# A change to a kernel

A Trainium2 kernel in raw Bass. Each change is traced through the code before it is run; then its result is given, and at the end why.

## The inputs

From the reference program:

~~~python
D_MODEL = 1024
BATCH = 1
SEQ = 256
DEPTH = 1
LRU_WIDTH = D_MODEL // 4
LRU_BLOCKS = 4
LRU_BLOCK_W = LRU_WIDTH // LRU_BLOCKS
LRU_CONV = 4
LRU_C = 8.0
GLA_HEADS = 4
GLA_DV = (D_MODEL // 4) // GLA_HEADS
GLA_DK = GLA_DV // 2
GLA_GATE_RANK = 16
GLA_TAU = 16.0
GLA_CHUNK = 64
MOBA_HEADS = 8
MOBA_DH = (D_MODEL // 2) // MOBA_HEADS
MOBA_BLOCK = 256
MOBA_TOPK = 3
MOBA_Q_CHUNK = 128
REL_BUCKETS = 32
REL_MAX_DIST = 128
D_FF = -(-8 * D_MODEL // (3 * 256)) * 256
GLA_QK_W = GLA_HEADS * GLA_DK
GLA_V_W = GLA_HEADS * GLA_DV
MOBA_W = MOBA_HEADS * MOBA_DH
D_MIX = LRU_WIDTH + GLA_V_W + MOBA_W
IN_SPLITS = (LRU_WIDTH, LRU_WIDTH, GLA_QK_W, GLA_QK_W, GLA_V_W, GLA_GATE_RANK, GLA_V_W, MOBA_W, MOBA_W, MOBA_W)
D_IN = sum(IN_SPLITS)
RMS_EPS = 1e-6
NEG_INF = -1e30
DEPTH_2 = 2
CHUNK = 64
N_A = DEPTH_2 // 2
N_B = DEPTH_2 - N_A
CONV_WIDTH = 3
N_HEADS = 16
HEAD_DIM = D_MODEL // N_HEADS
D_FF_2 = -(-8 * D_MODEL // (3 * 256)) * 256
Q_BLOCK = 128
N_MOD = 6
def setup_inputs(seed=0):
    out = dict(first_inputs(seed))
    for name, value in second_inputs(seed + 1).items():
        if name != "x":
            out[name + "_2"] = value
    return out
def setup_inputs(seed=0):
    import zlib
    import numpy as np
    out = dict(_drawn_inputs(seed))
    spreads = {}
    factors = {'post_mix_norm': 3.05,
     'pre_ffn_norm': 3.246,
     'post_ffn_norm': 4.436,
     'lru_ba': 64.0,
     'lru_bx': 44.181,
     'gla_gate_b': 8.0,
     'gla_norm': 3.808,
     'w_ada_kv_2': 3.003,
     'b_ada_kv_2': 8.0,
     'w_k_2': 4.225,
     'w_f_2': 8.0,
     'b_f_2': 6.888,
     'attn_w_q_2': 4.186}
    for name, (base, spread) in spreads.items():
        noise = np.random.default_rng([zlib.crc32(name.encode()), seed]).standard_normal(out[name].shape)
        drawn = base * np.exp(spread * noise) if base else spread * noise
        out[name] = __import__('jax').numpy.asarray(drawn.astype(out[name].dtype))
    for name, factor in factors.items():
        out[name] = (out[name] * factor).astype(out[name].dtype)
    return out
~~~

## The kernel

This version passes the check below. Parts that the changes do not touch are left out, as marked.

~~~python
import math
import numpy as np
import concourse.bass as bass
from concourse import mybir
from concourse.alu_op_type import AluOpType as ALU
F32 = mybir.dt.float32
F32R = mybir.dt.float32r
BF16 = mybir.dt.bfloat16
ACT = mybir.ActivationFunctionType
AX = mybir.AxisListType
P = 128
S = 256
NT = S // P
D = 1024
KB = D // P
DFF = 2816
COLS = 256
TURNS = DFF // COLS
SLOT = KB * COLS
NRAW, NHL, NADA = 6, 3, 2
AHEAD = 2
RMS_EPS, LN_EPS = 1e-6, 1e-5
# ... lines 23 to 27 left out
CHUNK = 64
FOX_HEADS, DH = 16, 64
class Track:
    def __init__(self, nc, engine, name):
        self.engine, self.sem, self.n = engine, nc.alloc_semaphore(name), 0
# ... lines 33 to 36 left out
    def wait(self, *tokens):
        for token in tokens:
            if token is not None:
                self.engine.wait_ge(*token)
def build(nc, t):
    pe, act, dve, pool, sp = nc.tensor, nc.scalar, nc.vector, nc.gpsimd, nc.sync
    PE, AC, DV, PO = (Track(nc, e, n) for e, n in ((pe, "pe_done"), (act, "act_done"), (dve, "dve_done"), (pool, "pool_done")))
    def sb(name, shape, dt=F32):
        return nc.alloc_sbuf_tensor(name, list(shape), dt)
    raw = sb("raw", [P, NRAW, SLOT])
    hi = sb("hi", [P, NHL, SLOT], F32R)
    lo = sb("lo", [P, NHL, SLOT], F32R)
    ada_raw = sb("ada_raw", [P, NADA, SLOT])
    x_res = sb("x_res", [P, NT, D])
    xs_a = sb("xs_a", [P, KB, 2, S], F32R)
    xs_b = sb("xs_b", [P, KB, 2, S], F32R)
    half = sb("half", [P, 2, 2, S])
    WORK = 11264
    work = sb("work", [P, WORK])
    ident = sb("ident", [P, P])
    ones = sb("ones", [P, P])
    zeros16 = sb("zeros16", [P, 512], BF16)
    cols_a = sb("cols_a", [P, 88])
    cols_b = sb("cols_b", [P, 96])
    cols_c = sb("cols_c", [P, 64])
    folded = sb("folded", [P, 2, 2, KB])
    ada_cols = sb("ada_cols", [P, 14 * KB])
    c_act = sb("c_act", [P, KB])
    small = sb("small", [P, 160])
    ps = nc.alloc_psum_tensor("ps", [P, 8, 512], F32)
    def view(base, at, *shape):
        n = int(np.prod(shape))
        ap = base[:, at:at + n]
        if len(shape) == 2:
            ap = ap.rearrange("p (a b) -> p a b", a=shape[0])
        if len(shape) == 3:
            ap = ap.rearrange("p (a b c) -> p a b c", a=shape[0], b=shape[1])
        return ap
    lent = raw[:, 3:6, :].rearrange("p a n -> p (a n)")
    raw_landed = [nc.alloc_semaphore(f"raw_landed{j}") for j in range(NRAW)]
    s_hi, s_lo, s_used = (nc.alloc_semaphore(n) for n in ("s_hi", "s_lo", "s_used"))
# ... lines 78 to 81 left out
    free = [[] for _ in range(NRAW)]
    next_place = 0
    loaded, split_next, ada_loaded, ada_next, ada_muls = 0, 0, 0, 0, 0
    def load(source, place=None):
        nonlocal loaded, next_place
        if place is None:
            place, next_place = next_place, (next_place + 1) % NRAW
        for token in free[place]:
            sp.wait_ge(*token)
        s = loaded
        loads[place] += 1
        dst = raw[:, place, :].rearrange("p (k n) -> p k n", k=source.shape[1])
        if source.shape[1] * source.shape[2] < SLOT:
            dst = raw[:, place, :].rearrange("p (k n) -> p k n", k=KB)[:, :, 0:source.shape[2]]
        sp.dma_start(dst, source).then_inc(raw_landed[place], 16)
        where[s] = (place, 16 * loads[place])
        free[place] = [(s_lo, s + 1)]
        loaded += 1
# ... lines 100 to 112 left out
    def f_source(w, col, n=COLS):
        return w.rearrange("(k p) n -> p k n", p=P)[:, :, col:col + n]
    def t_source(w, row):
        return w[row:row + 2 * P, :].rearrange("(k p) n -> p k n", p=P)
    def f_matmuls(h, bank, xs, blocks=2, xs_in=None):
# ... lines 118 to 132 left out
        for tb in range(NT):
# ... lines 134 to 145 left out
        for tb in range(NT):
# ... lines 147 to 154 left out
    def gemm(kind, *args):
        nonlocal gemm_next
        s = gemm_next
        gemm_next += 1
        while split_next <= min(s + AHEAD, loaded - 1):
            split()
        pe.wait_ge(s_lo, s + 1)
        kind(s % NHL, *args).then_inc(s_used, 1)
        return (s_used, s + 1)
# ... lines 164 to 167 left out
    def ada_fill():
        nonlocal ada_loaded
        while ada_queue and ada_loaded < ada_next + NADA:
            q = ada_loaded
            if q >= NADA:
                pool.wait_ge(s_ada_used, q - NADA + 1)
            pool.dma_start(ada_raw[:, q % NADA, :].rearrange("p (k n) -> p k n", k=2), ada_queue.pop(0)).then_inc(ada_landed[q % NADA], 16)
            ada_loaded += 1
# ... lines 176 to 195 left out
    def ada_finish(pairs, bank, *after):
        PE.wait((s_ada_mul, ada_muls), *after)
        for n, (chunk, index) in enumerate(pairs):
            for b in range(KB):
                last = pe.matmul(ps[:, bank, n * KB + b:n * KB + b + 1], acc[:, index, b * P:(b + 1) * P], ones[:, 0:1],
                                 start=True, stop=True)
        return pairs, bank, PE(last)
    def ada_columns(summed):
        pairs, bank, token = summed
        DV.wait(token)
        tokens = []
        for n, (chunk, index) in enumerate(pairs):
            kv = row_at["b_ada_kv_2"]
            if chunk < 6:
                bias, at = cols_b[:, 0:48], chunk * KB
            elif chunk < 8:
                bias, at = cols_a[:, kv:kv + 16], (chunk - 6) * KB
            else:
                bias, at = cols_b[:, 48:96], (chunk - 8) * KB
            dst = ada_cols[:, chunk * KB:(chunk + 1) * KB]
            tokens.append(DV(dve.tensor_tensor(dst, ps[:, bank, n * KB:(n + 1) * KB], bias[:, at:at + KB], ALU.add)))
            if chunk in (1, 4, 7, 9, 12):
# ... lines 218 to 229 stand in the diff
        AC.wait(PE(last))
        return AC(act.activation(dst, ps[:, bank:bank + 2, :].rearrange("p a n -> p (a n)"), ACT.Copy))
    small_landed = [nc.alloc_semaphore(f"small_landed{n}") for n in range(12)]
    n_small = [0] * 12
    def small_load(engine, group, dst, src):
        engine.dma_start(dst, src).then_inc(small_landed[group], 16)
        n_small[group] += 16
        return (small_landed[group], n_small[group])
    def as_rows(vector):
        letters = " ".join("abcd"[:len(vector.shape)])
        if len(vector.shape) > 1:
            vector = vector.rearrange(f"{letters} -> ({letters})")
# ... lines 242 to 268 stand in the diff
        token = PO(instruction)
        PO.wait(token)
        return token
    masks = sb("masks", [P, 264])
    gla_mask = masks[:, 0:128]
    head_ones = masks[:, 128:256]
    head_cols = masks[:, 256:260]
    pow_half = masks[:, 260:262]
    serial(pool.memset(ident[:, :], 0.0))
    ident_ok = serial(pool.affine_select(out=ident[:, :], in_=ident[:, :], compare_op=ALU.not_equal, fill=1.0, base=0,
                                         pattern=[[-1, P]], channel_multiplier=1))
    serial(pool.memset(pow_half, -0.5))
    scr = [view(work, 6 * D + n * D, D) for n in range(2)]
    row_gain = [view(work, 8 * D + n * D, D) for n in range(3)]
# ... lines 283 to 294 left out
    def split_into(dst, k, source, ready):
        AC.wait(ready)
        h_ok = AC(act.activation(dst[:, k:k + 2, 0, :], source, ACT.Copy))
        DV.wait(h_ok, ready)
        return DV(dve.tensor_tensor(dst[:, k:k + 2, 1, :], source, dst[:, k:k + 2, 0, :].bitcast(F32), ALU.subtract))
    def turn(source, ready, base, bank_free):
        got = []
        for tb in range(NT):
            PE.wait(ready[tb], *(bank_free if tb == 0 else ()))
            for k in range(KB):
                at = (k % 2) * S + tb * P
                tr = pe.transpose(ps[:, base + k // 2, at:at + P], source[tb][:, k * P:(k + 1) * P], ident[:, :])
                if tb == NT - 1 and k % 2:
                    got.append(PE(tr))
        return base, got
    def take(turned, dst, scale, shift=None, *after):
# ... lines 311 to 345 left out
        token = DV(dve.tensor_tensor(dst, ps[:, bank:bank + 2, 0:S], half[:, h, :, :], ALU.add))
# ... lines 347 to 353 left out
        token = DV(dve.tensor_tensor(dst, ps[0:16, bank, 0:S], half[0:16, h, 0, :], ALU.add))
# ... lines 355 to 358 left out
    def tokens_out(base):
        return [ps[:, base + 2 * tb:base + 2 * tb + 2, :].rearrange("p a n -> p (a n)") for tb in range(NT)]
    def add_rms(done, Y, gain, gain_ok, scratch_free=None):
        out, r_ok = [], []
        for tb in range(NT):
# ... lines 364 to 367 left out
        for tb in range(NT):
# ... lines 369 to 373 left out
    def normed(ready, on_vector=False):
        out, r_ok = [], []
        for tb in range(NT):
# ... lines 377 to 384 left out
        for tb in range(NT):
# ... lines 386 to 388 left out
    def layer_norm(done, Y, gate, gate_ok, *scratch_free):
        norm = []
        DV.wait(gate_ok, *scratch_free)
        for tb in range(NT):
            DV.wait(done[tb])
            a = DV(dve.tensor_tensor(scr[tb], Y[tb], gate, ALU.mult))
            DV.wait(a)
            z = DV(dve.scalar_tensor_tensor(scr[tb], x_res[:, tb, :], DEEPNORM_ALPHA, scr[tb], ALU.mult, ALU.add))
            DV.wait(z)
            bn = bn_tile[:, tb, :]
            dve.bn_stats(bn[:, 0:6], scr[tb][:, 0:512])
            b2 = DV(dve.bn_stats(bn[:, 6:12], scr[tb][:, 512:1024]))
            DV.wait(b2)
            ag = DV(dve.bn_aggr(bn[:, 12:14], bn[:, 0:12]))
            norm.append(rstd(bn[:, 13:14], bn[:, 14:15], LN_EPS, 1.0, ag))
        out = []
        for tb in range(NT):
            DV.wait(norm[tb])
            bn = bn_tile[:, tb, :]
            out.append(DV(dve.tensor_scalar(scr[tb], scr[tb], bn[:, 12:13], bn[:, 14:15], ALU.subtract, ALU.mult)))
        return out, a
    def residual(ready, gain, bias, rows_ok, turned):
        for tb in range(NT):
# ... lines 412 to 417 left out
    def fold(n, ln, layer, scale_chunk, after):
        g, b = (cols_c[:, ln_at[ln + x] + layer * KB:ln_at[ln + x] + (layer + 1) * KB] for x in ("_g_2", "_b_2"))
        sc = ada_cols[:, scale_chunk * KB:(scale_chunk + 1) * KB]
        sh = ada_cols[:, (scale_chunk - 1) * KB:scale_chunk * KB]
        DV.wait(after)
        DV(dve.tensor_tensor(folded[:, n, 0, :], g, sc, ALU.mult))
        c = DV(dve.tensor_tensor(folded[:, n, 1, :], b, sc, ALU.mult))
        DV.wait(c)
        c = DV(dve.tensor_tensor(folded[:, n, 1, :], folded[:, n, 1, :], sh, ALU.add))
        return (lambda k: folded[:, n, 0, k:k + 1]), (lambda k: folded[:, n, 1, k:k + 1]), c
    def row_load(n, source, *after):
        PO.wait(*after)
        flat = bass.AP(tensor=source.tensor, offset=source.offset, ap=[[0, P], [1, D]])
        with nc.allow_non_contiguous_dma(reason="one row on all partitions"):
            return small_load(pool, 9 + n, row_gain[n], flat)
# ... lines 433 to 449 left out
        for tb, (at, n) in enumerate(QUERY_BLOCKS):
# ... lines 451 to 481 left out
    def weigh(probs_t, values, dst, k, ready, *after):
        PE.wait(ready, *after)
        for j in range(4):
            out = ps[64 * (j % 2):64 * (j % 2) + 64, 4, (j // 2) * S:(j // 2) * S + S]
            pe.matmul(out, values(0, j), probs_t[:, j, 0:S], start=True, stop=False, skip_group_check=True)
            last = pe.matmul(out[:, P:S], values(1, j), probs_t[:, j, S:S + P], start=False, stop=True, skip_group_check=True)
        return split_into(dst, k, ps[:, 4, :].rearrange("p (a n) -> p a n", a=2), PE(last))
    def values(tile, j0):
        return lambda kb, j: tile[:, kb, 64 * (j0 + j):64 * (j0 + j) + 64]
    def head(tile, j0):
        return lambda j: tile[64 * (j % 2):64 * (j % 2) + 64, (j0 + j) // 2, :]
    bank_free = {0: None, 2: None, 4: None, 6: None}
    which = [0]
    def next_bank(bank):
        if bank is None:
# ... lines 497 to 502 stand in the diff
        bank_free[b] = f_sum(b, gemm(f_matmuls, b, xs, 2, xs_in), dst, *dst_free)
        return bank_free[b]
    def project16(dst, xs, *dst_free, bank=None, xs_in=None):
        b = next_bank(bank)
        PE.wait(bank_free[b])
        bank_free[b] = f_sum16(b, gemm(f_matmuls, b, xs, 1, xs_in), dst, *dst_free)
        return bank_free[b]
    def project_v(dst, xs, *dst_free):
        b = next_bank(None)
        PE.wait(bank_free[b])
        AC.wait(gemm(v_matmuls, b, xs), *dst_free)
        bank_free[b] = AC(act.activation(dst, ps[:, b, :].rearrange("p (a n) -> p a n", a=NT), ACT.Copy))
        return bank_free[b]
    w_in, w_out = t["w_in"][0], t["w_out"][0]
# ... lines 517 to 522 stand in the diff
    moba_bias = view(work, 4096, 8, S)
    probs, probs_t = view(work, 6144, 4, 384), view(work, 7680, 4, 384)
    gqk, gout, gv, lru_g = (view(work, 9216 + 512 * n, 2, S) for n in range(4))
    from_last = view(lent, 0, 8, S)
# ... lines 527 to 529 left out
    aa, uu, hh, tt = (view(lent, 2056 + 512 * n, 2, S) for n in range(4))
    zz, ee, cum, qd = (view(lent, 4104 + 256 * n, S) for n in range(4))
    wab = view(lent, 5128, 4, P)
    glr = view(lent, 5640, S)[0:16, :]
    kd = view(work, 6144, 4, S)
    klast_t = view(work, 7168, NT, P)
    oo, osq = view(work, 7424, 2, S), view(work, 7936, 2, S)
    attn = view(work, 1024, 8, P)
    state = view(work, 2048, 3, S)
    soft, soft2 = sb("soft", [P, 16]), sb("soft2", [P, 16])
    x_ready = normed(x_in, on_vector=True)
# ... lines 541 to 568 stand in the diff
                              channel_multiplier=-1))
    serial(pool.memset(gla_mask[0:64, 64:128], 0.0))
    for h in range(2):
        serial(pool.memset(head_ones[64 * h:64 * h + 64, 64 * h:64 * h + 64], 1.0))
# ... lines 573 to 592 stand in the diff
            return dve.scalar_tensor_tensor(out, s_, DH ** -0.5, b, ALU.mult, ALU.add)
        return write
    def conv(dst, src, taps, weight, bias, ready, *free_):
        DV.wait(ready, *free_)
        for b in range(2):
            if bias is None:
                token = DV(dve.tensor_scalar(dst[:, b, :], src[:, b, 0:S], weight(0, b), None, ALU.mult))
            else:
                token = DV(dve.tensor_scalar(dst[:, b, :], src[:, b, 0:S], weight(0, b), bias(b), ALU.mult, ALU.add))
        for j in range(1, taps):
            DV.wait(token)
# ... lines 604 to 624 stand in the diff
    pz = serial(pool.memset(xpad[:, :, 0:3], 0.0))
    lx_ok = project(xpad[:, :, 3:], xs_a, pz)
    p_ok = divide(probs, e_ok)
    AC.wait(c1)
    c2 = AC(act.activation(ee, zz, ACT.Abs)); AC.wait(c2)
    c2 = AC(act.activation(ee, ee, ACT.Exp, scale=-1.0)); AC.wait(c2)
    c2 = AC(act.activation(ee, ee, ACT.Ln, bias=1.0))
    gv_ok = project_v(gv, xs_a)
    pt_ok = turn_probs(probs, probs_t, p_ok)
    xc_ok = conv(xc, xpad, 4, lambda j, b: col("lru_conv_w", 2 * j + b), lambda b: col("lru_conv_b", b), lx_ok)
    ada_step(0, 0)
    v_ok = project_v(mv[:, :, 0:COLS], xs_a)
    o_ok = weigh(probs_t, values(mv, 0), xs_b, 4, pt_ok, v_ok)
    q_ok = project(mq[:, 2:4, :], xs_a)
# ... lines 639 to 647 left out
    e_ok = softmax(probs, soft, moba_logits(1), s_ok, pt_ok)
    v_ok = project_v(mv[:, :, COLS:], xs_a)
# ... lines 650 to 652 left out
        last = pe.matmul(ps[:, b + n // 2, (n % 2) * S:(n % 2) * S + S], wab[:, n, :], xc[:, n % 2, :], start=True, stop=True)
# ... lines 654 to 659 left out
    bank_free[b] = ri_ok
# ... lines 661 to 667 left out
    a2 = DV(dve.reciprocal(sv(1), sv(1))); PO.wait(a2)
# ... lines 669 to 676 left out
    serial(pool.tensor_scalar(sv(3), sv(3), 2.0, None, ALU.mult))
    serial(pool.tensor_tensor(sv(3), sv(3), sv(4), ALU.add))
# ... lines 679 to 710 stand in the diff
    a_ok = DV(dve.tensor_tensor(aa, aa, hh, ALU.mult))
    AC.wait(b3)
# ... lines 713 to 741 stand in the diff
        rows = slice(64 * (c % 2), 64 * (c % 2) + 64)
        bank, at = kv_bank[c]
        last = pe.matmul(ps[:, bank, at:at + S], klast_t[rows, c // 2, :], gv[rows, c // 2, :], start=True, stop=True)
# ... lines 745 to 748 left out
    for c in (1, 2):
        f0 = DV(dve.scalar_tensor_tensor(state[:, c, :], state[:, c - 1, :], decay[:, c:c + 1], kvs[c], ALU.mult, ALU.add)); DV.wait(f0)
# ... lines 751 to 756 stand in the diff
        for c in range(1, 4):
            pe.matmul(ps[:, 4, hp * S + c * CHUNK:hp * S + (c + 1) * CHUNK], state[:, c - 1, hp * P:(hp + 1) * P],
                      qd[:, c * CHUNK:(c + 1) * CHUNK], start=first, stop=False, skip_group_check=True)
            first = False
    for h in range(4):
        for pr in range(2):
            last = pe.matmul(ps[64 * (h % 2):64 * (h % 2) + 64, 4, (h // 2) * S + pr * P:(h // 2) * S + (pr + 1) * P],
# ... lines 764 to 771 stand in the diff
    serial(pool.tensor_tensor(tt, lru_g, lru_g, ALU.mult))
    serial(pool.tensor_scalar(tt, tt, 0.044715, 1.0, ALU.mult, ALU.add))
    k1 = serial(pool.tensor_tensor(tt, tt, lru_g, ALU.mult))
    AC.wait(k1, go_ok, klt_ok, am_ok)
    k2 = AC(act.activation(tt, tt, ACT.Sigmoid, scale=2.0 * math.sqrt(2.0 / math.pi)))
    gsig = view(work, 7936 + 512, 2, S)
    g9 = AC(act.activation(gsig, gout, ACT.Sigmoid))
    AC.wait(og)
    g2 = AC(act.activation(osq, out_gla, ACT.Square))
    g1 = AC(act.activation(oo, out_gla, ACT.Copy))
    PO.wait(k2)
    k3 = serial(pool.tensor_tensor(tt, tt, lru_g, ALU.mult))
# ... lines 784 to 810 stand in the diff
    names = ("gate_low", "gate_sum", "gate_sig", "silu_ok", "up_low", "up_sum", "h_ok", "h_hi", "h_lo")
    F = {n: nc.alloc_semaphore("ffn_" + n) for n in names}
# ... lines 813 to 820 left out
    def feed_forward(number, weights, x_ok, y_free, scr_free, ada=None):
# ... lines 822 to 833 left out
        def hidden(turn_, s, u):
            n = turn_ + (base + 1)
            for d, name in enumerate(("gate", "up")):
# ... lines 837 to 839 left out
                act.activation(half[:, d, :, :], ps[:, 2 * d:2 * d + 2, S:2 * S], ACT.Copy).then_inc(F[name + "_low"], 1)
                dve.wait_ge(F[name + "_low"], n)
                if turn_ is not 0:
                    dve.wait_ge(F["h_lo"], base + turn_)
                dve.tensor_tensor(gg[:, d, :, :], ps[:, 2 * d:2 * d + 2, 0:S], half[:, d, :, :], ALU.add).then_inc(F[name + "_sum"], 1)
                if d == 0:
                    act.wait_ge(F["gate_sum"], n)
                    act.activation(sig, gg[:, 0, :, :], ACT.Sigmoid).then_inc(F["gate_sig"], 1)
                    pool.wait_ge(F["gate_sig"], n)
                    pool.tensor_tensor(gg[:, 0, :, :], gg[:, 0, :, :], sig, ALU.mult).then_inc(F["silu_ok"], 1)
                    yield
# ... lines 851 to 857 stand in the diff
            dve.tensor_tensor(hs[:, u, :, 1, :], gg[:, 1, :, :], hs[:, u, :, 0, :].bitcast(F32), ALU.subtract).then_inc(F["h_lo"], 1)
            yield
        def down_part(turn_, s, u):
            pe.wait_ge(s_lo, s[1] + 1)
            pe.wait_ge(F["h_lo"], turn_ + (base + 1))
            t_matmuls(s[0] % NHL, 4, hs[:, u], 0, False, False).then_inc(s_used, 1)
# ... lines 864 to 873 left out
        place_of = lambda n: (n - s0 + p0) % NRAW
# ... lines 875 to 881 stand in the diff
            s_reg = i * 6 + loop_s
            for n in range(6):
                turn_col = (i * 2 + (1 + n // 3)) * COLS
                place = place_of(loop_s + n)
# ... lines 886 to 889 left out
                sp.wait_ge(s_lo, s_reg + (n - NRAW + 1))
                sp.dma_start(raw[:, place, :].rearrange("p (k n) -> p k n", k=src.shape[1]), src).then_inc(raw_landed[place], 16)
            for v in range(2):
# ... lines 893 to 919 left out
                split_at(3)
# ... lines 921 to 927 stand in the diff
        loaded += 6 * iterations
# ... lines 929 to 934 left out
        for place in range(NRAW):
# ... lines 936 to 941 left out
    rows_ok = row_load(0, t["post_mix_norm"][0], table_ok, gla_ok)
# ... lines 943 to 946 left out
    done = closed(gemm(t_matmuls, 0, xs_b, 2, False, True))
    ready = add_rms(done, Y, row_gain[0], rows_ok, gla_ok)
    y_read = ready[-1]
    ready = normed(ready)
    turned = turn(scr, ready, 4, [g4])
    xs_ready = take(turned, xs_a, lambda k: col("pre_ffn_norm", k))
    feed_forward(0, ffn, xs_ready, None, None, t["w_ada_2"][0])
    rows_ok = row_load(0, t["post_ffn_norm"][0], y_read)
# ... lines 955 to 961 left out
    done = last_down(0)
    sums = ada_finish([(c, c) for c in range(3)], 0, (F["up_sum"], TURNS))
    Y = tokens_out(4)
    ready = add_rms(done, Y, row_gain[0], rows_ok)
# ... lines 966 to 983 stand in the diff
        ada_step((step + 1) // 4, (step + 1) % 4)
# ... lines 985 to 987 left out
        m_ok = DV(dve.tensor_tensor(bb_, bb_, cc_, ALU.mult))
# ... lines 989 to 1006 stand in the diff
    res_ok = residual(ready, row_gain[0], row_gain[2], None, turned)
    feed_forward(1, ffn, xs_ready, mods, res_ok, t["w_ada_2"][1])
    rows_ok = row_load(0, t["ln2_g_2"][0], res_ok)
# ... lines 1010 to 1012 left out
    fox += [f_source(w, j * COLS) for w, j in ((w_k, 0), (w_q, 0), (w_k, 1), (w_q, 1), (w_k, 2), (w_k, 3), (w_q, 2), (w_q, 3))]
# ... lines 1014 to 1041 stand in the diff
    serial(pool.memset(sel, 0.0))
    serial(pool.affine_select(out=sel, in_=sel, compare_op=ALU.not_equal, fill=1.0, base=0,
# ... lines 1044 to 1046 left out
    serial(pool.affine_select(out=causal[:, 0:P], in_=causal[:, 0:P], compare_op=ALU.is_ge, fill=NEG, base=0, pattern=[[-1, P]],
                              channel_multiplier=1))
    causal_ok = serial(pool.affine_select(out=causal[:, P:], in_=causal[:, P:], compare_op=ALU.is_ge, fill=NEG, base=P,
                                          pattern=[[-1, S]], channel_multiplier=1))
    PE.wait(mods)
# ... lines 1052 to 1056 left out
    V = tokens_out(0)
    DV.wait(v_done, lent_free)
    v_ok = DV(dve.tensor_copy(vN[:, 0, :], V[0]))
# ... lines 1060 to 1094 left out
    q_ok = fox_query(0)
    PE.wait(c5, bank_free[4])
    for tb in range(NT):
        last = pe.transpose(ps[:, 4, tb * 16:tb * 16 + 16], ff[:, tb * P:(tb + 1) * P], ident[0:16, 0:16])
    DV.wait(PE(last))
    fc_ok = DV(dve.tensor_copy(f_cols, ps[:, 4, 0:32]))
    e_ok = fox_scores(0, q_ok, fc_ok, causal_ok, nf_ok, k_ok, bank_free[6])
    k_ok = fox_keys(1)
    q_ok = fox_query(1)
    p_ok = divide(probs, e_ok)
    k_ok2 = fox_keys(2)
    pt_ok = turn_probs(probs, probs_t, p_ok)
    k_ok3 = fox_keys(3)
# ... lines 1108 to 1118 stand in the diff
    fox_output(0)
    p_ok = divide(probs, e_ok)
    fox_output(1)
    pt_ok = turn_probs(probs, probs_t, p_ok, o_ok1)
    o_ok2 = weigh(probs_t, values(vN, 8), xs_b, 4, pt_ok)
    e_ok = fox_scores(3, q_ok3, k_ok3, o_ok2)
    fox_output(2)
# ... lines 1126 to 1140 stand in the diff
    res_ok = residual(ready, row_gain[0], row_gain[2], None, turned)
# ... lines 1142 to 1148 stand in the diff
    ready, y_read = layer_norm(done, tokens_out(4), row_gain[1], gate_ok, res_ok)
    DV.wait(*rows_ok)
    s_out = nc.alloc_semaphore("s_out")
    out = t["out"].rearrange("a (t p) n -> p (a t) n", p=P)
    for tb in range(NT):
        DV.wait(ready[tb])
        token = DV(dve.tensor_tensor(scr[tb], scr[tb], row_gain[0], ALU.mult))
        DV.wait(token)
        token = DV(dve.tensor_tensor(scr[tb], scr[tb], row_gain[2], ALU.add))
        sp.wait_ge(*token)
# ... lines 1159 to 1167 left out
    nf = np.maximum(n, 1).astype(np.float32)
# ... lines 1169 to 1183 left out
    t["bucket_onehot"] = nc.dram_tensor("bucket_onehot", (32, S), _mybir.dt.float32, kind="ExternalInput").ap()
    t["bias_table"] = nc.dram_tensor("bias_table", (8, 512), _mybir.dt.float32, kind="Internal").ap()
# ... lines 1186 to 1189 left out
~~~

## The check

Each version is built for the chip and then run in the instruction-level simulator with its race detector on. The run must end, and the outputs must be finite and agree with the reference within bounds. A version can fail by a data race, a semaphore race, a deadlock, NaN or inf, wrong values, a read of memory that it has not written, or a refusal by the build. The simulator fills memory that was never written with NaN and refuses most reads of bytes that still belong to an earlier tile.

## Change 1, to the kernel above

~~~diff
--- before.py
+++ after.py
@@ -218,12 +218,14 @@
                 DV.wait(tokens[-1])
                 tokens[-1] = DV(dve.tensor_scalar(dst, dst, 1.0, None, ALU.add))
         return tokens[-1]
-    def spread(chunk, dst, scratch, bank, *after):
+    def diagonal(chunk, scratch, *after):
         AC.wait(*after)
         for b in range(KB):
             token = AC(act.activation(scratch[:, b * P:(b + 1) * P], ident[:, :], ACT.Copy,
                                       scale=ada_cols[:, chunk * KB + b:chunk * KB + b + 1]))
-        PE.wait(token)
+        return token
+    def spread(diagonals, dst, scratch, bank, *after):
+        PE.wait(diagonals, *after)
         for b in range(KB):
             last = pe.matmul(ps[:, bank + b // 4, (b % 4) * P:(b % 4) * P + P], ones[:, :], scratch[:, b * P:(b + 1) * P],
                              start=True, stop=True)
@@ -242,27 +244,31 @@
         return vector.rearrange("(r p) -> r p", p=P)
     x_view = t["x"].rearrange("a (t p) n -> p (a t) n", p=P)
     x_in = [small_load(sp, tb, x_res[:, tb, :], x_view[:, tb, :]) for tb in range(NT)]
+    turns = [0]
+    def either():
+        turns[0] += 1
+        return (act, sp)[turns[0] % 2]
     rows_a, rows_b, rows_c = (view(work, 10240 + P * n, P) for n in range(3))
     row_at, n_rows = {}, 0
     for name in ("pre_mix_norm", "pre_ffn_norm", "c_2", "lru_conv_w", "lru_conv_b", "lru_ba", "lru_bx", "lru_lambda",
                  "gla_gate_b", "gla_norm", "conv_w_2", "b_ada_kv_2"):
         flat = as_rows(t[name])
-        rows_in = small_load(act, 2, rows_a[n_rows:n_rows + flat.shape[0], :], flat)
+        rows_in = small_load(either(), 2, rows_a[n_rows:n_rows + flat.shape[0], :], flat)
         row_at[name] = n_rows
         n_rows += flat.shape[0]
-    rows_in = small_load(act, 2, rows_b[0:96, :], as_rows(t["b_ada_2"]))
+    rows_in = small_load(either(), 2, rows_b[0:96, :], as_rows(t["b_ada_2"]))
     onehot = view(work, 9216, S)[0:32, :]
     rel = view(work, 9472, 8)[0:32, :]
-    rel_in = small_load(act, 3, onehot, t["bucket_onehot"])
-    rel_in = small_load(act, 3, rel, t["rel_bias"])
+    rel_in = small_load(either(), 3, onehot, t["bucket_onehot"])
+    rel_in = small_load(either(), 3, rel, t["rel_bias"])
     ln_at = {}
     for n, name in enumerate(("ln1_g_2", "ln1_b_2", "ln2_g_2", "ln2_b_2")):
         ln_at[name] = n * 16
-        ln_in = small_load(act, 4, rows_c[n * 16:n * 16 + 16, :], as_rows(t[name]))
+        ln_in = small_load(either(), 4, rows_c[n * 16:n * 16 + 16, :], as_rows(t[name]))
     gate_w2 = small[0:RANK, 32:160]
-    w2_in = small_load(act, 5, gate_w2, t["gla_gate_w2"][0])
+    w2_in = small_load(either(), 5, gate_w2, t["gla_gate_w2"][0])
     b_f = small[0:FOX_HEADS, 0:1]
-    w2_in = small_load(act, 5, b_f, t["b_f_2"].rearrange("(h a) -> h a", a=1))
+    w2_in = small_load(either(), 5, b_f, t["b_f_2"].rearrange("(h a) -> h a", a=1))
     def col(name, n=0):
         return cols_a[:, row_at[name] + n:row_at[name] + n + 1]
     def serial(instruction):
@@ -497,6 +503,8 @@
             which[0] ^= 2
             bank = which[0]
         return bank
+    def bank_of_next():
+        return which[0] ^ 2
     def project(dst, xs, *dst_free, bank=None, xs_in=None):
         b = next_bank(bank)
         PE.wait(bank_free[b])
@@ -517,6 +525,8 @@
     order = ["g_lr", "gq", "mq", "mk", "lru_x", "gv", "mv", "mq+", "mk+", "mv+", "lru_g", "g_out"]
     for n, name in enumerate(order):
         load(f_source(w_in, OFF[name.strip("+")] + COLS * name.count("+")), (n + 2) % 3)
+    for n, row in enumerate((512, 768, 0, 256)):
+        load(t_source(w_out, row), (len(order) + n + 2) % 3)
     ada_queue += [ada_source(t["w_ada_2"][0], 0, part) for part in range(4)]
     mq, mk = view(work, 1024, 4, S), view(work, 2048, 4, S)
     mv = view(work, 3072, NT, MOBA)
@@ -541,28 +551,25 @@
     ones_ok = serial(pool.memset(ones[:, :], 1.0))
     table = view(work, 9728, 512)[0:8, :]
     t0 = serial(pool.memset(table, NEG))
-    flip = view(work, 1024, P)
+    flip = view(lent, 4872, P)
     serial(pool.memset(flip, 0.0))
     flip_ok = serial(pool.affine_select(out=flip, in_=flip, compare_op=ALU.not_equal, fill=1.0, base=1 - P, pattern=[[1, P]],
                                         channel_multiplier=1))
-    PE.wait(ident_ok, rows_in)
+    turned = turn(scr, x_ready, 4, [ident_ok])
+    PE.wait(rows_in, ln_in, rel_in)
     pe.transpose(ps[:, 0, 0:n_rows], rows_a[0:n_rows, :], ident[0:n_rows, 0:n_rows])
-    rows_t = PE(pe.transpose(ps[:, 1, 0:96], rows_b[0:96, :], ident[0:96, 0:96]))
+    pe.transpose(ps[:, 1, 0:96], rows_b[0:96, :], ident[0:96, 0:96])
+    rows_t = PE(pe.transpose(ps[:, 1, 96:160], rows_c[0:64, :], ident[0:64, 0:64]))
+    bias_mm = PE(pe.matmul(ps[0:8, 2, 0:S], rel, onehot, start=True, stop=True))
     DV.wait(rows_t)
     cols_ok = DV(dve.tensor_copy(cols_a[:, 0:n_rows], ps[:, 0, 0:n_rows]))
-    colsb_ok = DV(dve.tensor_copy(cols_b[:, :], ps[:, 1, 0:96]))
-    turned = turn(scr, x_ready, 4, [])
-    PE.wait(rel_in)
-    bias_mm = PE(pe.matmul(ps[0:8, 2, 0:S], rel, onehot, start=True, stop=True))
+    xs_ready = take(turned, xs_a, lambda k: col("pre_mix_norm", k), None, cols_ok)
+    DV(dve.tensor_copy(cols_b[:, :], ps[:, 1, 0:96]))
+    colsb_ok = DV(dve.tensor_copy(cols_c[:, :], ps[:, 1, 96:160]))
     AC.wait(bias_mm, t0)
     table_ok = AC(act.activation(table[:, 0:S], ps[0:8, 2, 0:S], ACT.Copy))
     PO.wait(table_ok)
     written = small_load(pool, 6, t["bias_table"], table)
-    xs_ready = take(turned, xs_a, lambda k: col("pre_mix_norm", k), None, cols_ok)
-    PO.wait(written)
-    toeplitz = bass.AP(tensor=t["bias_table"].tensor, offset=t["bias_table"].offset, ap=[[1, P], [512, 8], [1, S]])
-    with nc.allow_non_contiguous_dma(reason="Toeplitz rows overlap"):
-        bias_in = small_load(pool, 7, from_last, toeplitz)
     serial(pool.memset(gla_mask, 1.0))
     serial(pool.memset(masks[:, 128:260], 0.0))
     serial(pool.affine_select(out=gla_mask, in_=gla_mask, compare_op=ALU.is_ge, fill=0.0, base=0, pattern=[[1, P]],
@@ -573,20 +580,17 @@
     for h in range(4):
         masks_ok = serial(pool.memset(head_cols[32 * h:32 * h + 32, h:h + 1], 1.0))
     serial(pool.memset(zeros16[:, :], 0.0))
+    PO.wait(written)
+    toeplitz = bass.AP(tensor=t["bias_table"].tensor, offset=t["bias_table"].offset, ap=[[1, P], [512, 8], [1, S]])
+    with nc.allow_non_contiguous_dma(reason="Toeplitz rows overlap"):
+        bias_in = small_load(pool, 7, from_last, toeplitz)
     serial(pool.memset(wab, 0.0))
     for g in range(4):
         part = slice(64 * (g % 2), 64 * (g % 2) + 64)
         small_load(pool, 8, wab[part, g // 2, part], t["lru_wa"][0, g])
         wab_in = small_load(pool, 8, wab[part, 2 + g // 2, part], t["lru_wx"][0, g])
-    bank_free[0] = bank_free[2] = table_ok
+    bank_free[0], bank_free[2] = colsb_ok, table_ok
     bank_free[4] = bank_free[6] = xs_ready[-1]
-    AC.wait(cols_ok)
-    c_cols = cols_a[:, row_at["c_2"]:row_at["c_2"] + KB]
-    c_sig = AC(act.activation(c_act[:, :], c_cols, ACT.Sigmoid))
-    DV.wait(c_sig)
-    c_ok = DV(dve.tensor_tensor(c_act[:, :], c_act[:, :], c_cols, ALU.mult))
-    DV.wait(c_ok)
-    ada_fill()
     def moba_logits(g):
         def write(j, tb, out, s_):
             b = moba_bias[:, 4 * g + j, :] if tb else moba_bias[:, 4 * g + j, P:S]
@@ -604,21 +608,26 @@
             for b in range(2):
                 token = DV(dve.scalar_tensor_tensor(dst[:, b, :], src[:, b, j:j + S], weight(j, b), dst[:, b, :], ALU.mult, ALU.add))
         return token
-    glr_ok = project16(glr, xs_a, colsb_ok, xs_in=xs_ready)
+    glr_ok = project16(glr, xs_a, colsb_ok, bank=0, xs_in=xs_ready)
+    qk_ok = project(gqk, xs_a, bias_mm, bank=2)
     PE.wait(flip_ok, bias_in, bank_free[4])
     for n in range(4):
         last = pe.matmul(ps[:, 4 + n, :], flip, from_last[:, 2 * n:2 * n + 2, :].rearrange("p a n -> p (a n)"), start=True, stop=True)
     AC.wait(PE(last))
     bias_ok = AC(act.activation(moba_bias.rearrange("p a n -> p (a n)"), ps[:, 4:8, :].rearrange("p a n -> p (a n)"), ACT.Copy))
-    PE.wait(ln_in, w2_in, glr_ok, bias_ok)
-    pe.transpose(ps[:, 4, 0:64], rows_c[0:64, :], ident[0:64, 0:64])
+    q_ok = project(mq[:, 0:2, :], xs_a)
+    PE.wait(w2_in, glr_ok, bias_ok)
     gz = PE(pe.matmul(ps[:, 5, 0:S], gate_w2, glr, start=True, stop=True))
     DV.wait(gz)
-    lnc_ok = DV(dve.tensor_copy(cols_c[:, :], ps[:, 4, 0:64]))
     c1 = DV(dve.tensor_scalar(zz, ps[:, 5, 0:S], col("gla_gate_b"), None, ALU.add))
-    qk_ok = project(gqk, xs_a, lnc_ok)
-    q_ok = project(mq[:, 0:2, :], xs_a, bias_ok)
     k_ok = project(mk[:, 0:2, :], xs_a)
+    AC.wait(cols_ok)
+    c_cols = cols_a[:, row_at["c_2"]:row_at["c_2"] + KB]
+    c_sig = AC(act.activation(c_act[:, :], c_cols, ACT.Sigmoid))
+    DV.wait(c_sig)
+    c_ok = DV(dve.tensor_tensor(c_act[:, :], c_act[:, :], c_cols, ALU.mult))
+    DV.wait(c_ok)
+    ada_fill()
     s_ok = scores(head(mq, 0), head(mk, 0), None, q_ok, k_ok, c1)
     e_ok = softmax(probs, soft, moba_logits(0), s_ok, bias_ok)
     PO.wait(bias_ok)
@@ -679,32 +688,52 @@
     sp_ok = serial(pool.tensor_scalar(sv(3), sv(3), 4.0, None, ALU.mult))
     lg_ok = project(lru_g, xs_a)
     pt_ok = turn_probs(probs, probs_t, p_ok)
+    go_ok = project(gout, xs_a)
+    o_ok2 = weigh(probs_t, values(mv, 4), xs_b, 6, pt_ok, v_ok)
+    e_neg, e_last, klast = uu[:, 0, :], uu[:, 1, :], hh[:, 0, :]
     AC.wait(cum_ok)
     e1 = AC(act.activation(ee, cum, ACT.Exp))
-    DV.wait(e1, qk_ok)
-    qd_ok = DV(dve.scalar_tensor_tensor(qd, gqk[:, 0, :], 32.0 ** -0.5, ee, ALU.mult, ALU.mult))
-    AC.wait(qd_ok)
-    e2 = AC(act.activation(ee, cum, ACT.Exp, scale=-1.0))
-    PO.wait(e2, qk_ok, masks_ok, pt_ok)
-    serial(pool.tensor_tensor(zz, gqk[:, 1, :], ee, ALU.mult))
-    for h in range(4):
-        kd_ok = PO(pool.tensor_scalar(kd[:, h, :], zz, head_cols[:, h:h + 1], None, ALU.mult))
+    e2 = AC(act.activation(e_neg, cum, ACT.Exp, scale=-1.0))
     last_cum = cum.rearrange("p (c n) -> p c n", n=CHUNK)[:, :, CHUNK - 1]
-    AC.wait(kd_ok)
     for c in range(S // CHUNK):
-        e4 = AC(act.activation(ee[:, c * CHUNK:(c + 1) * CHUNK], cum[:, c * CHUNK:(c + 1) * CHUNK], ACT.Exp, scale=-1.0,
+        e4 = AC(act.activation(e_last[:, c * CHUNK:(c + 1) * CHUNK], cum[:, c * CHUNK:(c + 1) * CHUNK], ACT.Exp, scale=-1.0,
                                bias=cum[:, (c + 1) * CHUNK - 1:(c + 1) * CHUNK]))
     decay = soft[:, 0:4]
     AC.wait(p_ok[1], p_ok[3])
     e5 = AC(act.activation(decay, last_cum, ACT.Exp))
-    PO.wait(e4, kd_ok)
-    kl_ok = PO(pool.tensor_tensor(zz, gqk[:, 1, :], ee, ALU.mult))
+    DV.wait(e1, e2, qk_ok, masks_ok, pt_ok)
+    qd_ok = DV(dve.scalar_tensor_tensor(qd, gqk[:, 0, :], 32.0 ** -0.5, ee, ALU.mult, ALU.mult))
+    DV.wait(DV(dve.tensor_tensor(zz, gqk[:, 1, :], e_neg, ALU.mult)))
+    for h in range(4):
+        kd_ok = DV(dve.tensor_scalar(kd[:, h, :], zz, head_cols[:, h:h + 1], None, ALU.mult))
+    DV.wait(e4)
+    kl_ok = DV(dve.tensor_tensor(klast, gqk[:, 1, :], e_last, ALU.mult))
+    PE.wait(kd_ok, qd_ok, o_ok2)
+    for h in range(4):
+        for pr in range(2):
+            n = 2 * h + pr
+            last = pe.matmul(ps[:, 4 + n // 4, (n % 4) * P:(n % 4) * P + P], kd[:, h, pr * P:(pr + 1) * P], qd[:, pr * P:(pr + 1) * P],
+                             start=True, stop=True)
+    at_ok = PE(last)
+    PE.wait(kl_ok)
+    for tb in range(NT):
+        last = pe.transpose(ps[:, 6, tb * P:(tb + 1) * P], klast[:, tb * P:(tb + 1) * P], ident[:, :])
+    kt = PE(last)
+    AC.wait(kt, kl_ok)
+    klt_ok = AC(act.activation(klast_t, ps[:, 6, 0:S].rearrange("p (a n) -> p a n", a=NT), ACT.Copy))
+    DV.wait(at_ok)
+    for n in range(2):
+        am_ok = DV(dve.tensor_tensor(attn[:, 4 * n:4 * n + 4, :], ps[:, 4 + n, :].rearrange("p (a n) -> p a n", a=4),
+                                     gla_mask[:, None, :].to_broadcast([P, 4, P]), ALU.mult))
+    PE.wait(o_ok, bank_free[0], bank_free[2])
+    Y = tokens_out(0)
+    gemm(t_matmuls, 0, xs_b, 4, True, False)
     AC.wait(sp_ok, ri_ok)
     for b in range(2):
         w_ok = AC(act.activation(tt[:, b, :], ri[:, b, :], ACT.Tanh, scale=sv(3)[:, b:b + 1]))
     PO.wait(w_ok)
     b1 = PO(pool.tensor_scalar(aa, tt, -1.0, 1.0, ALU.mult, ALU.add))
-    DV.wait(w_ok)
+    DV.wait(w_ok, kt)
     b2 = DV(dve.tensor_scalar(hh, tt, 1.0, None, ALU.add)); DV.wait(b2, b1)
     b3 = DV(dve.tensor_scalar(tt, tt, 1e-30, None, ALU.max))
     b4 = DV(dve.reciprocal(hh, hh)); DV.wait(b4)
@@ -713,29 +742,10 @@
     rt = AC(act.activation(tt, tt, ACT.Sqrt))
     PO.wait(ri_ok)
     b7 = serial(pool.tensor_tensor(xc, xc, ri[:, 2:4, :], ALU.mult))
-    o_ok = weigh(probs_t, values(mv, 4), xs_b, 6, pt_ok, v_ok)
-    go_ok = project(gout, xs_a)
     DV.wait(rt, a_ok)
     b5 = DV(dve.scalar_tensor_tensor(uu, tt, 2.0, hh, ALU.mult, ALU.mult)); DV.wait(b5)
     b6 = DV(dve.memset(uu[:, :, 0:1], 1.0)); DV.wait(b6, b7)
     b8 = DV(dve.tensor_tensor(uu, uu, xc, ALU.mult)); DV.wait(b8)
-    PE.wait(kd_ok, qd_ok, o_ok)
-    for h in range(4):
-        for pr in range(2):
-            n = 2 * h + pr
-            last = pe.matmul(ps[:, 4 + n // 4, (n % 4) * P:(n % 4) * P + P], kd[:, h, pr * P:(pr + 1) * P], qd[:, pr * P:(pr + 1) * P],
-                             start=True, stop=True)
-    at_ok = PE(last)
-    PE.wait(kl_ok)
-    for tb in range(NT):
-        last = pe.transpose(ps[:, 6, tb * P:(tb + 1) * P], zz[:, tb * P:(tb + 1) * P], ident[:, :])
-    kt = PE(last)
-    AC.wait(kt, kl_ok)
-    klt_ok = AC(act.activation(klast_t, ps[:, 6, 0:S].rearrange("p (a n) -> p a n", a=NT), ACT.Copy))
-    DV.wait(at_ok)
-    for n in range(2):
-        am_ok = DV(dve.tensor_tensor(attn[:, 4 * n:4 * n + 4, :], ps[:, 4 + n, :].rearrange("p (a n) -> p a n", a=4),
-                                     gla_mask[:, None, :].to_broadcast([P, 4, P]), ALU.mult))
     PE.wait(klt_ok, gv_ok)
     kv_bank = ((6, 0), (7, 0), (6, S))
     for c in range(3):
@@ -751,6 +761,7 @@
     for h in range(4):
         part = state[:, :, 64 * h:64 * h + 64]
         st_ok = DV(dve.tensor_scalar(part, part, head_cols[:, h:h + 1], None, ALU.mult))
+    gemm(t_matmuls, 0, xs_b, 6, False, False)
     PE.wait(st_ok, am_ok)
     first = True
     for hp in range(2):
@@ -764,8 +775,6 @@
                              gv[:, pr, 64 * h:64 * h + 64], attn[:, 2 * h + pr, :], start=False, stop=True, skip_group_check=True)
     og = PE(last)
     out_gla = ps[:, 4, :].rearrange("p (a n) -> p a n", a=2)
-    for n, row in enumerate((512, 768, 0, 256)):
-        load(t_source(w_out, row), (len(order) + n + 2) % 3)
     for b in range(2):
         h_ok = DV(dve.tensor_tensor_scan(hh[:, b, :], aa[:, b, :], uu[:, b, :], 0.0, ALU.mult, ALU.add))
     PO.wait(lg_ok, w_ok, rt, b5)
@@ -784,27 +793,24 @@
     DV.wait(k3, h_ok)
     k4 = DV(dve.tensor_tensor(hh, hh, tt, ALU.mult))
     lru_ok = split_into(xs_b, 0, hh, k4)
-    PE.wait(lru_ok, o_ok, bank_free[0], bank_free[2])
-    Y = tokens_out(0)
-    for n, k0 in enumerate((4, 6, 0)):
-        done = gemm(t_matmuls, 0, xs_b, k0, n == 0, False)
-        if n == 0:
-            PE.wait(g2, masks_ok)
-            g3 = PE(pe.matmul(ps[:, 5, :], head_ones, osq.rearrange("p a n -> p (a n)"), start=True, stop=True))
-            DV.wait(g3)
-            g4 = DV(dve.tensor_scalar(osq, ps[:, 5, :].rearrange("p (a n) -> p a n", a=2), 1.0 / 64, RMS_EPS, ALU.mult, ALU.add))
-            AC.wait(g4)
-            g5 = AC(act.activation(osq, osq, ACT.Sqrt))
-            PO.wait(g9)
-            g10 = serial(pool.tensor_tensor(gsig, gsig, gout, ALU.mult))
-            DV.wait(g5)
-            g6 = DV(dve.reciprocal(osq, osq))
-            DV.wait(g1, g10)
-            for b in range(2):
-                g8 = DV(dve.scalar_tensor_tensor(oo[:, b, :], oo[:, b, :], col("gla_norm", b), gsig[:, b, :], ALU.mult, ALU.mult))
-            DV.wait(g6, g8)
-            g11 = DV(dve.tensor_tensor(oo, oo, osq, ALU.mult))
-            gla_ok = split_into(xs_b, 2, oo, g11)
+    PE.wait(lru_ok)
+    gemm(t_matmuls, 0, xs_b, 0, False, False)
+    PE.wait(g2, masks_ok)
+    g3 = PE(pe.matmul(ps[:, 5, :], head_ones, osq.rearrange("p a n -> p (a n)"), start=True, stop=True))
+    DV.wait(g3)
+    g4 = DV(dve.tensor_scalar(osq, ps[:, 5, :].rearrange("p (a n) -> p a n", a=2), 1.0 / 64, RMS_EPS, ALU.mult, ALU.add))
+    AC.wait(g4)
+    g5 = AC(act.activation(osq, osq, ACT.Sqrt))
+    PO.wait(g9)
+    g10 = serial(pool.tensor_tensor(gsig, gsig, gout, ALU.mult))
+    DV.wait(g5)
+    g6 = DV(dve.reciprocal(osq, osq))
+    DV.wait(g1, g10)
+    for b in range(2):
+        g8 = DV(dve.scalar_tensor_tensor(oo[:, b, :], oo[:, b, :], col("gla_norm", b), gsig[:, b, :], ALU.mult, ALU.mult))
+    DV.wait(g6, g8)
+    g11 = DV(dve.tensor_tensor(oo, oo, osq, ALU.mult))
+    gla_ok = split_into(xs_b, 2, oo, g11)
     for place in (3, 4, 5):
         free[place] = [lru_ok, gla_ok]
     next_place = 3
@@ -851,7 +857,6 @@
             dve.wait_ge(F["up_sum"], n)
             dve.wait_ge(F["silu_ok"], n)
             dve.tensor_tensor(gg[:, 1, :, :], gg[:, 0, :, :], gg[:, 1, :, :], ALU.mult).then_inc(F["h_ok"], 1)
-            yield
             act.wait_ge(F["h_ok"], n)
             act.activation(hs[:, u, :, 0, :], gg[:, 1, :, :], ACT.Copy).then_inc(F["h_hi"], 1)
             dve.wait_ge(F["h_hi"], n)
@@ -875,7 +880,7 @@
         count = {place_of(loop_s + n): 16 * (loads[place_of(loop_s + n)] + 1) for n in range(6)}
         split(loop_s, place_of(loop_s), count[place_of(loop_s)], loop_s)
         parts = hidden(0, s, 0)
-        for _ in range(3):
+        for _ in range(2):
             next(parts)
         iterations = (TURNS - 1) // 2
         with nc.Fori(0, iterations, 1) as i:
@@ -921,7 +926,6 @@
                 next(parts)
                 if ada is not None:
                     next(ada_parts[1])
-                next(parts)
                 down_part(turn_ - 1, (s[0] + 2, s[1] + 2), 1 - u)
         for n in range(6):
             loads[place_of(loop_s + n)] += iterations
@@ -966,18 +970,18 @@
     mods = ada_columns(sums)
     half_free[0] = half_free[1] = (F["up_sum"], TURNS)
     turned = turn([x_res[:, tb, :] for tb in range(NT)], ready, 0, [mods])
-    sums = ada_finish([(c, c) for c in range(3, 6)], 4, ready[-1])
     xs_ready = take(turned, xs_a, acol(1), acol(0), mods)
-    mods = ada_columns(sums)
-    bank_free.update({0: xs_ready[-1], 2: xs_ready[-1], 4: mods, 6: ready[-1]})
-    cpad, cc_, vv_, bb_ = view(work, 3 * D, 2, S + 2), view(work, 3 * D + 520, 2, S), view(work, 3 * D + 1032, 2, S), view(work, 3 * D + 1544, 2, S)
+    bank_free.update({0: xs_ready[-1], 2: xs_ready[-1], 4: ready[-1], 6: ready[-1]})
+    cpad, cc_, vv_, bb_ = view(work, 6 * D, 2, S + 2), view(work, 6 * D + 520, 2, S), view(work, 6 * D + 1032, 2, S), view(work, 6 * D + 1544, 2, S)
     PO.wait(ready[-1], mods)
     pz = serial(pool.memset(cpad[:, :, 0:2], 0.0))
     ada_fill()
-    mixed, step = None, 0
+    mixed, step, mixed_j = None, 0, []
     for j in range(4):
         c_ok = project(cc_, xs_a, mixed, mods, xs_in=xs_ready if j == 0 else None)
         ada_step(step // 4, step % 4)
+        if j == 2:
+            gate_ok = spread(diag_ok, row_gain[1], row_gain[2], 4, ready[-1])
         v_ok = project(vv_, xs_a, mixed)
         PO.wait(c_ok, v_ok, mixed)
         u_ok = serial(pool.tensor_tensor(cpad[:, :, 2:], cc_, vv_, ALU.mult))
@@ -989,18 +993,21 @@
         mixed = split_into(xs_b, 2 * j, bb_, m_ok)
         ada_step((step + 2) // 4, (step + 2) % 4)
         step += 3
+        mixed_j.append(mixed)
         if j == 1:
-            gate_ok = spread(2, row_gain[1], row_gain[2], 4, mods, ready[-1])
-    row_gain_ok = row_load(0, t["ln1_g_2"][0], ready[-1])
-    rows_ok = [row_gain_ok, row_load(2, t["ln1_b_2"][0], gate_ok)]
+            diag_ok = diagonal(2, row_gain[2], mods)
+    rows_ok = [row_load(0, t["ln1_g_2"][0], mixed), row_load(2, t["ln1_b_2"][0], gate_ok)]
     ffn = ffn_load(t["ffn_w_gate_2"][0], t["ffn_w_up_2"][0], t["ffn_w_down_2"][0])
-    PE.wait(mixed, gate_ok, ready[-1])
+    PE.wait(gate_ok, ready[-1])
     for n in range(4):
+        PE.wait(mixed_j[n])
         done = closed(gemm(t_matmuls, 4, xs_b, 2 * n, n == 0, n == 3))
-    ready, y_read = layer_norm(done, Y, row_gain[1], gate_ok)
+    sums = ada_finish([(c, c) for c in range(3, 6)], 0, bank_free[0])
+    ready, y_read = layer_norm(done, Y, row_gain[1], gate_ok, mixed)
+    mods = ada_columns(sums)
     scale, shift, f_ok = fold(0, "ln1", 0, 4, mods)
-    turned = turn(scr, ready, 0, [bank_free[0], bank_free[2]])
-    sums = ada_finish([(6, 0), (7, 1), (8, 2)], 4, y_read)
+    turned = turn(scr, ready, 0, [mods, bank_free[0], bank_free[2]])
+    sums = ada_finish([(7, 1), (8, 2)], 4, y_read)
     xs_ready = take(turned, xs_a, scale, shift, f_ok)
     mods = ada_columns(sums)
     PO.wait(*rows_ok)
@@ -1014,28 +1021,28 @@
     fox += [t_source(w_o, n * 2 * P) for n in range(4)]
     for n, src in enumerate(fox):
         load(src, (n + 1) % 3)
-    gate_ok = spread(5, row_gain[1], row_gain[2], 0, (F["up_sum"], 2 * TURNS), res_ok, y_read)
+    diag_ok = diagonal(5, row_gain[2], res_ok, y_read)
+    gate_ok = spread(diag_ok, row_gain[1], row_gain[2], 0, (F["up_sum"], 2 * TURNS))
     rows_ok = [rows_ok, row_load(2, t["ln2_b_2"][0], gate_ok)]
     done = last_down(1)
     PE.wait(gate_ok)
-    sums = ada_finish([(8 + c, c) for c in range(1, 5)], 0)
+    sums = ada_finish([(6, 0), (9, 1), (10, 2)], 0)
     ready, y_read = layer_norm(done, Y, row_gain[1], gate_ok)
     mods = ada_columns(sums)
     scale, shift, f_ok = fold(0, "ln2", 0, 7, mods)
     scale2, shift2, f_ok = fold(1, "ln2", 0, 9, mods)
     half_free[0] = half_free[1] = (F["up_sum"], 2 * TURNS)
     turned = turn(scr, ready, 4, [y_read])
-    sums = ada_finish([(13, 5)], 1)
     xs_ready = take(turned, xs_b, scale, shift, f_ok)
-    mods = ada_columns(sums)
     PO.wait(*rows_ok)
     res_ok = residual(ready, row_gain[0], row_gain[2], None, turned)
     kT = view(lent, 0, KB, S)
-    vN = view(lent, 2048, NT, D)
-    qT = [view(lent, 4096 + 512 * n, 2, S) for n in range(4)]
+    qT = [view(lent, 2048 + 512 * n, 2, S) for n in range(4)]
+    vN = view(lent, 4096, NT, D)
     probs, probs_t = view(work, 0, 4, 384), view(work, 1536, 4, 384)
-    sel = view(work, 3072, FOX_HEADS, P)[0:16]
-    zf, ef, ff, nf = (view(work, 5120 + S * n, S)[0:16, :] for n in range(4))
+    idle = ada_raw[:, :, :].rearrange("p a n -> p (a n)")
+    sel = view(idle, 0, FOX_HEADS, P)[0:16]
+    zf, ef, ff, nf = (view(idle, 2048 + S * n, S)[0:16, :] for n in range(4))
     f_cols = small[:, 32:64]
     lent_free = (s_lo, fox_base)
     PO.wait(mods)
@@ -1108,11 +1115,14 @@
     AC.wait(k_ok3)
     o_ok0 = weigh(probs_t, values(vN, 0), xs_b, 0, pt_ok, v_ok, v_ok2)
     e_ok = fox_scores(1, q_ok, k_ok, o_ok0)
+    sums = ada_finish([(8 + c, c) for c in range(3, 6)], bank_of_next(), bank_free[bank_of_next()])
+    bank_free[bank_of_next()] = late_mods = ada_columns(sums)
+    diag_ok = diagonal(10, row_gain[2], res_ok)
     q_ok2 = fox_query(2)
     p_ok = divide(probs, e_ok)
     q_ok3 = fox_query(3)
     pt_ok = turn_probs(probs, probs_t, p_ok, o_ok0)
-    gate_ok = spread(10, row_gain[1], row_gain[2], 2, res_ok, q_ok2, q_ok3)
+    gate_ok = spread(diag_ok, row_gain[1], row_gain[2], 2, q_ok2, q_ok3)
     o_ok1 = weigh(probs_t, values(vN, 4), xs_b, 2, pt_ok)
     e_ok = fox_scores(2, q_ok2, k_ok2, o_ok1)
     PE.wait(gate_ok, q_ok3)
@@ -1126,15 +1136,15 @@
     p_ok = divide(probs, e_ok)
     pt_ok = turn_probs(probs, probs_t, p_ok, o_ok2)
     o_ok3 = weigh(probs_t, values(vN, 12), xs_b, 6, pt_ok)
-    for place in (3, 4, 5):
-        free[place] = [pt_ok, o_ok3]
+    free[3] = free[4] = [e_ok[0]]
+    free[5] = [o_ok3]
     next_place = 3
     rows_ok = [row_load(0, t["ln1_g_2"][1], res_ok), row_load(2, t["ln1_b_2"][1], gate_ok)]
     ffn = ffn_load(t["ffn_w_gate_2"][1], t["ffn_w_up_2"][1], t["ffn_w_down_2"][1])
     PE.wait(o_ok3)
     done = closed(fox_output(3))
     ready, y_read = layer_norm(done, tokens_out(0), row_gain[1], gate_ok, res_ok)
-    scale, shift, f_ok = fold(0, "ln1", 1, 12, mods)
+    scale, shift, f_ok = fold(0, "ln1", 1, 12, late_mods)
     turned = turn(scr, ready, 4, [o_ok3])
     xs_ready = take(turned, xs_a, scale, shift, f_ok)
     PO.wait(*rows_ok)
@@ -1142,7 +1152,8 @@
     PE.wait(y_read)
     feed_forward(2, ffn, xs_ready, xs_ready[-1], res_ok)
     rows_ok = row_load(0, t["ln2_g_2"][1], res_ok)
-    gate_ok = spread(13, row_gain[1], row_gain[2], 0, (F["up_sum"], 3 * TURNS), res_ok)
+    diag_ok = diagonal(13, row_gain[2], res_ok)
+    gate_ok = spread(diag_ok, row_gain[1], row_gain[2], 0, (F["up_sum"], 3 * TURNS))
     rows_ok = [rows_ok, row_load(2, t["ln2_b_2"][1], gate_ok)]
     PE.wait(gate_ok)
     done = last_down(2)
~~~

### Trace

**Step 1. Hunks in order.**
- `spread` is split into `diagonal` (ACT fills scratch) and `spread` (PE sums, ACT copies out).
- `either()` alternates act and sp for the small loads; groups 2 to 5.
- `bank_of_next()` returns `which[0] ^ 2`.
- The four `w_out` loads move up behind `order`.
- Start: `flip` goes to `lent` 4872; all row transposes and `bias_mm` follow `turn`, in banks 0, 1 and 2; `cols_c` is filled here.
- The Toeplitz load moves later on pool; the `c_act` block moves behind `k_ok`; `bank_free[0]` and `[2]` are seeded separately.
- glr takes bank 0 and gqk bank 2.
- GLA: exponentials go to `uu`, `klast` to `hh`, products move from pool to DVE, attention moves earlier, `w_out` gemms are spread out.
- `hidden` loses one yield.
- Ada sums for chunks 3-5, 6 and 11-13 move later; `cpad` moves to 6*D; the gate spread is split over j=1 and j=2.
- Fox: `qT` and `vN` swap, `sel` and `zf` move to `ada_raw`, `free[3..5]` change.

**Step 2. Can a wait on a shared small semaphore pass early?** Two queues now increment one group. `small_load` returns the running total; the tokens used are the last ones (group 2: 13 loads, 208; group 3: 32; group 4: 64; group 5: 32). Each wait needs every increment, so queue order is irrelevant.

**Step 3. Startup banks.** `turn(scr, x_ready, 4, [ident_ok])` fills 4-7. Rows go to bank 0, to bank 1 columns 0-95 and 96-159, and `bias_mm` to bank 2. `colsb_ok` is the last DVE copy of banks 0 and 1 and seeds `bank_free[0]`. `table_ok` reads bank 2 and seeds `bank_free[2]`. With explicit banks `which` stays 0, so mq takes bank 2 and waits `qk_ok`.

Does gqk overwrite live bytes? It covers work 9216-9727, onto `onehot` and `rel`; `project(gqk, xs_a, bias_mm, bank=2)` carries their reader. `rows_c` (10496) lies under gv, whose gemm follows the transposes on PE.

**Step 4. `flip` at lent 4872-4999.** It lies inside `qd` (4872-5127); `from_last` ends at 2048 and `wab` starts at 5128. Places 3-5 receive no early load, since `(n + 2) % 3` gives 0-2. `qd` is written after `DV.wait(e1, e2, qk_ok, masks_ok, pt_ok)`, and `pt_ok` lies behind the flip matmuls in PE order and behind `bias_ok`. The `gz` matmul into bank 5 waits `bias_ok`.

`c_act` is now made after `k_ok`. The printed `ada_step(0, 0)` comes later still, and `DV.wait(c_ok)` is kept.

**Step 5. Early `w_out` loads.** Loads 12-15 take places 2, 0, 1, 2. Load 12 waits for the split of load 9, and so on. Gemm 10 now splits up to 12, whose hi slot 0 needs gemm 9, already issued. Gemm 12 splits 14, needing gemm 11. Row order 512, 768, 0, 256 matches k = 4, 6, 0, 2. No cycle appears.

**Step 6. GLA buffers.** Is `e_neg` or `klast` overwritten before its reader? `uu` is rewritten by b5, on DVE behind DVE waits that cover `kl_ok`. `hh` is rewritten by b2 after `DV.wait(w_ok, kt)`, and `kt` is the PE transpose that reads `klast`. `kd` (6144-7167) lies over `probs`, whose last PE read is covered by `pt_ok`. `attn` lies over mq; `at_ok` follows the scores on PE.

Bank 4 is held by the second weigh until `o_ok2`, which `PE.wait(kd_ok, qd_ok, o_ok2)` names. Whether the omitted lines touch `uu` before `cum_ok` is not shown.

**Step 7. Open accumulation.** `gemm(t_matmuls, 0, xs_b, 4, True, False)` opens banks 0-3 after `bank_free[0]` and `bank_free[2]`, both set by the last projects. Until the closing gemm the printed matmuls use banks 4-7 only. The Trainium skill states that a clear covers one bank and its written quadrants, so these groups survive. k=4 has `o_ok`; k=6 follows the PE wait on `o_ok2`; k=0 waits `lru_ok`.

**Step 8. Yields.** The old `hidden` needed three `next` calls: two are printed in the loop tail, so one is in the omitted part. Now two yields, two calls, and `range(2)` for the first turn. Removing the yield leaves h_ok on DVE, h_hi on ACT, h_lo on DVE, an acyclic chain.

**Step 9. Acc rows.** The definition of `acc` is omitted. Conv runs 12 steps, rows 0-2 (chunks 6, 7, 8). Rows 3-5 stay until `ada_finish(range(3, 6))` behind the conv gemms, and `mods` then precedes `fold(0, "ln1", 0, 4, mods)`. Row 0 (chunk 6) must survive feed_forward 1. The old reads took rows 1-5 after it, which fits its writing only those. Its consumer, `fold(0, "ln2", 0, 7, mods)`, follows the finish of (6, 0).

Chunks 9 and 10 come in the same finish. Chunks 11-13 arrive as `late_mods`, before fold 12 and `diagonal(13)`.

**Step 10. `cpad` at 6144.** `bb_` ends at 6144+1544+512 = 8200, eight floats into `row_gain[0]`. The row load now waits `mixed`, the last reader. `layer_norm(..., mixed)` protects `scr`. The first cc_ write follows `take`, which follows the turn after `ready`.

The gate spread in banks 4 and 5 waits `ready[-1]`; the gemms into 4-7 wait `gate_ok`. Scratch `row_gain[2]` is reloaded after `gate_ok`. Bank 0 after `ada_finish` is guarded by `mods` in `turn`.

**Step 11. Fox.** `ada_raw` holds 4096 floats; `sel` ends at 2048, `nf` at 3072. `PO.wait(mods)` follows the PE wait on all ada products, so its readers are done. The old `sel` to `nf` span, 3072-6143, is left alone by the printed views; omitted views cannot be judged.

`bank_of_next()` gives one value in all three uses, and `fox_query(2)` then waits `late_mods`.

**Step 12. `free[3] = free[4] = [e_ok[0]]`.** `kT` is place 3, `qT` place 4, `vN` place 5. The last readers of `kT` and `qT` are the scores of group 3. Does the first softmax token lie behind every score matmul? `scores` hands `s_ok` to `softmax`, both bodies omitted. If `s_ok` is one token of the last matmul, it does; if it were per head, SP could overwrite `kT` early. The printed lines do not settle it. `vN` is held to `o_ok3`, the last weigh.

**Step 13. Weighing.** No printed line shows a fault. The riskiest new access is the FFN load into places 3 and 4 behind `e_ok[0]`; a data race there is the leading alternative. Among printed lines, the riskiest reuse is `klast` in `hh`, closed by `DV.wait(w_ok, kt)`. The forecast is a pass.

Verdict before the run: it passes the check (chance of passing: 72 in 100).

### Result

The version failed with a data race.

~~~text
RaceCondition: Single-core race (core 0)
READ(raw) without proper synchronization with prior op WRITE(raw) that updates raw_landed5 to 240, but this READ only waited on raw_landed5 >= 224. The prior op is SDMA packets on HWDGE queue of SP (qSPDynamicHW) engines 0,1,2,3,4,5,6,7,8,9,10,11,12,13,14,15 (#130 on engine 0).
Prior Instruction I-5714 :  SP DMACopy out=[dt.float32@raw_set+10240:[[12288, 128], [256, 8], [1, 256]], R64[SP_bcreg0_lo:SP_bcreg0_hi]] in=[dt.float32@in_ffn_w_gate_2_set:R[SP_tmp_5712][[2816, 128], [360448, 8], [1, 256]], R64[SP_bcreg0_lo:SP_bcreg0_hi]] queue=qSPDynamicHW mode=Copy oob_is_err=True cce_op=AluOpType.bypass single_packet=False ant_dge_precooked=True  update:S[raw_landed5]+=16
Current Instruction I-5406 :  PE Matmult wait:S[act_done]>=229 out=[dt.float32@ps_set+2048:[[4096, 64], [1, 256]]] in=[dt.float32@work_set+1536:[[11264, 128], [1, 256]], dt.float32@raw_set+11008:[[12288, 128], [1, 64]]] start_tensor_calc=True stop_tensor_calc=False tile_size=(128, 64) tile_position=(0, 0) 
~~~

## Trying a fix

The write fills `raw` from 10240, place 5, and lifts `raw_landed5` to 240. The matmul reads `raw` at 11008, which is `vN` column 768: the first matmul of `weigh(probs_t, values(vN, 12), xs_b, 6, pt_ok)`. `down_part` takes `s[0] + 2`, so `ffn_load` likely issues only gate and up of turn 0, to places 3 and 4; the next gate goes to place 5 inside `nc.Fori`. That DMA waits on `s_lo`, never on `free[5]`. Before the change the place 3 load waited for `o_ok3`, and SP order covered place 5; `free[3] = free[4] = [e_ok[0]]` removed that cover. SP needs `o_ok3` before the loop. A wait just after `ffn_load` supplies it and keeps the early loads. At the other printed setting, place 3 carries both tokens itself.

~~~diff
--- before.py
+++ after.py
@@ -1142,4 +1142,5 @@
     rows_ok = [row_load(0, t["ln1_g_2"][1], res_ok), row_load(2, t["ln1_b_2"][1], gate_ok)]
     ffn = ffn_load(t["ffn_w_gate_2"][1], t["ffn_w_up_2"][1], t["ffn_w_down_2"][1])
+    sp.wait_ge(*o_ok3)
     PE.wait(o_ok3)
     done = closed(fox_output(3))
~~~

SP passes the new wait only after the DVE result of the last weigh, so every loop DMA follows the last `vN` read. A deadlock is unlikely: the w_out loads of the attention were queued on SP earlier, and `o_ok3` needs no later load. The PE reads of places 3 and 4 ran before the reported read without a report, which favours `e_ok[0]`. What remains is a hidden fault after it, in `fold` 12, `diagonal(13)` or the numbers. Chance of passing: 87 in 100.

The patched version passed the check.

The run confirms that the missing order was `o_ok3` on SP before the loop; the patched version was not run on a chip. The patch cures the fault and keeps `e_ok[0]`: only the loop's loads wait longer. `free[4] = [e_ok[0], o_ok3]` should also do, holding the up load too; it was not run. That `ffn_load` issues two loads is read from the loop, as its body is left out. "w_out loads of the attention": those blocks come from `w_o`.

## Why change 1 failed

The deciding rule is the code's own: `free[place]` is a list that `load()` turns into waits on SP, and a DMA issued elsewhere is held only by its own waits and by earlier ones in SP's order. The `s_lo` wait of the loop's first load, the reported one, asks only for the split of the first `w_o` block, if two loads come before the loop. A chip could give wrong values: the Trainium skill's architecture overview calls unsynchronised access to the same memory a real hazard, and gate weights could replace V (not run).

The trace in hindsight. Step 12 went wrong: "`vN` is held to `o_ok3`, the last weigh." It took the entry in `free[5]` for a wait, without asking which instruction reads it. Printed code points to the answer, though the body of `ffn_load` is left out: `for token in free[place]` stands in `load()`, while the `Fori` body issues its own `sp.dma_start(raw[:, place, :]...`. The turn columns start at turn 1 (`(1 + n // 3)`), which, with down one turn late, shows how few loads come before the loop.

Step 12 spent its doubt on places 3 and 4. The patched version keeps `e_ok[0]` there and passes, so that doubt is not borne out in the simulator. Step 13 repeats the error by naming places 3 and 4 as the leading risk. Its "No printed line shows a fault" is false as well, since the wait in `load()` and the loop's own wait are both printed. Step 8 opened `hidden` and its yields, but never the loads of the same loop.

To carry over. When per-slot release tokens are narrowed, find for each slot the instruction that really waits on its token. A loop that issues its own DMAs may skip the list and have been safe only through a stronger wait earlier on the same queue.
